# A change to a kernel

A Trainium2 kernel in Tile. Each change is traced through the code before it is run; then its result is given, and at the end why.

## The inputs

From the reference program:

~~~python
D_MODEL = 1024
BATCH = 1
SEQ = 1024
DEPTH = 1
DEC_BATCH = 8
DEC_SEQ = 8
PAST_LEN = 2048
PAGE_SIZE = 128
N_HEADS = 8
Q_LORA = 384
KV_LORA = 256
NOPE_DIM = 128
ROPE_DIM = 64
V_DIM = D_MODEL // N_HEADS
D_CONV = D_MODEL
CONV_W = 3
D_FF = 4 * D_MODEL
Q_BLOCK = 128
ROPE_THETA = 10000.0
EPS = 1e-6
ATTN_SCALE = (NOPE_DIM + ROPE_DIM) ** -0.5
IN_SPLITS = (Q_LORA, Q_LORA + KV_LORA, Q_LORA + KV_LORA + ROPE_DIM,
             Q_LORA + KV_LORA + ROPE_DIM + D_CONV,
             Q_LORA + KV_LORA + ROPE_DIM + 2 * D_CONV,
             Q_LORA + KV_LORA + ROPE_DIM + 3 * D_CONV)
D_IN = Q_LORA + KV_LORA + ROPE_DIM + 3 * D_CONV + 2 * D_MODEL
kernel_name = "hybrid_mla_shortconv_adaln_decoder_step"
_drawn_inputs = setup_inputs
def setup_inputs(seed: int = 0) -> dict:
    key = jax.random.key(seed)
    ks = jax.random.split(key, 24)
    n_pages = PAST_LEN // PAGE_SIZE
    n_used = DEC_BATCH * n_pages
    n_pool = (n_used * 5) // 4
    f32 = jnp.float32
    nrm = lambda k, s, sc: jax.random.normal(k, s, f32) * sc
    page_table = jax.random.permutation(ks[0], n_pool)[:n_used].reshape(DEC_BATCH, n_pages).astype(jnp.int32)
    return {
        "x_prompt": nrm(ks[1], (BATCH, SEQ, D_MODEL), 1.0),
        "x_sample": nrm(ks[2], (DEC_BATCH, DEC_SEQ, D_MODEL), 1.0),
        "cache_ckv": nrm(ks[3], (DEPTH, n_pool, PAGE_SIZE, KV_LORA), 1.0),
        "cache_krope": nrm(ks[4], (DEPTH, n_pool, PAGE_SIZE, ROPE_DIM), 1.0),
        "state_conv": nrm(ks[5], (DEPTH, DEC_BATCH, CONV_W - 1, D_CONV), 0.5),
        "page_table": page_table,
        "c_prompt": nrm(ks[6], (BATCH, D_MODEL), 1.0),
        "c_sample": nrm(ks[7], (DEC_BATCH, D_MODEL), 1.0),
        "w_ada": nrm(ks[8], (DEPTH, D_MODEL, 6 * D_MODEL), 0.5 * D_MODEL ** -0.5),
        "b_ada": nrm(ks[9], (DEPTH, 6 * D_MODEL), 0.02),
        "g_attn": 1.0 + nrm(ks[10], (DEPTH, D_MODEL), 0.02),
        "w_in": nrm(ks[11], (DEPTH, D_MODEL, D_IN), D_MODEL ** -0.5),
        "g_q": 1.0 + nrm(ks[12], (DEPTH, Q_LORA), 0.02),
        "w_q_b": nrm(ks[13], (DEPTH, Q_LORA, N_HEADS * (NOPE_DIM + ROPE_DIM)), Q_LORA ** -0.5),
        "g_kv": 1.0 + nrm(ks[14], (DEPTH, KV_LORA), 0.02),
        "w_kv_b": nrm(ks[15], (DEPTH, KV_LORA, N_HEADS * (NOPE_DIM + V_DIM)), KV_LORA ** -0.5),
        "conv_w": nrm(ks[16], (DEPTH, CONV_W, D_CONV), CONV_W ** -0.5),
        "w_o": nrm(ks[17], (DEPTH, D_MODEL, D_MODEL), D_MODEL ** -0.5),
        "g_mlp": 1.0 + nrm(ks[18], (DEPTH, D_MODEL), 0.02),
        "w_1": nrm(ks[19], (DEPTH, D_MODEL, D_FF), D_MODEL ** -0.5),
        "w_2": nrm(ks[20], (DEPTH, D_FF, D_MODEL), D_FF ** -0.5),
        "g_final": 1.0 + nrm(ks[21], (D_MODEL,), 0.02),
    }
def setup_inputs(seed=0):
    import zlib
    import numpy as np
    out = dict(_drawn_inputs(seed))
    spreads = {}
    factors = {'cache_ckv': 8.0,
     'cache_krope': 8.0,
     'g_q': 8.0,
     'w_q_b': 3.474,
     'g_kv': 2.911,
     'g_mlp': 6.673,
     'g_final': 7.713,
     'state_conv': 2.679}
    for name, (base, spread) in spreads.items():
        noise = np.random.default_rng([zlib.crc32(name.encode()), seed]).standard_normal(out[name].shape)
        drawn = base * np.exp(spread * noise) if base else spread * noise
        out[name] = __import__('jax').numpy.asarray(drawn.astype(out[name].dtype))
    for name, factor in factors.items():
        out[name] = (out[name] * factor).astype(out[name].dtype)
    return out
~~~

## The kernel

This version passes the check below. Parts that the changes do not touch are left out, as marked.

~~~python
from contextlib import ExitStack
import concourse.bass as bass
import concourse.tile as tile
from concourse import mybir
from concourse._compat import with_exitstack
from concourse.masks import make_identity
F32 = mybir.dt.float32
F32R = mybir.dt.float32r
I32 = mybir.dt.int32
AF = mybir.ActivationFunctionType
ALU = mybir.AluOpType
AX = mybir.AxisListType
PSUM = bass.MemoryType.PSUM
DRAM = bass.MemoryType.DRAM
P = 128
D = 1024
KT = D // P
TP = 1024
NSEQ = 8
NTOK = 8
NS = NSEQ * NTOK
T = TP + NS
CH = [(0, 364), (364, 362), (726, 362)]
NH = 8
QL = 384
CL = 256
FF = 4096
NPG = 16
PAST = 2048
NEWK = PAST + NS
EPS = 1e-6
SCALE = (128 + 64) ** -0.5
PG = 2
BK, BV = 3, 3
NB = 12
XL, XS = (0, 1), (2, 3)
RQ, RD = 2.5, 3.8
C_GA, C_GM, C_GF, C_GQ, C_GKV, C_CW, C_BADA = 0, 8, 16, 24, 27, 29, 53
NCV = 101
@with_exitstack
def hybrid_step(ctx, tc, xT, cT, wada, cvec, win, wqbs, wqn, wqr, wuk, wuv, wukT, wo, w1, w2,
                ktab, ntab, state, ptab, ropeT, ropeS, triM, decM,
                yT, ckvT, krT, convT):
    nc = tc.nc
    def pool(**k):
        if k.get("space") != DRAM:
            k["reuse_waits"] = "tile"
        return tc.tile_pool(**k)
    def scope():
        return ctx.enter_context(ExitStack())
    const = ctx.enter_context(pool(name="const", bufs=1))
    dram = ctx.enter_context(pool(name="dram", bufs=1, space=DRAM))
    def bc(ap, n):
        return ap.unsqueeze(len(ap.shape)).broadcast_to(list(ap.shape) + [n])
    def f(ap):
        return ap.bitcast(F32)
    def split(h, l, src, eng=None):
        nc.scalar.copy(h, src)
        (eng or nc.vector).tensor_tensor(l, src, f(h), ALU.subtract)
    def seqs(ap):
        return ap.rearrange("p (b t) -> p b t", t=NTOK)
    cv = const.tile([P, NCV], F32, name="cv")
    cin = const.tile([P, KT, 10], F32, name="cin")
    nc.sync.dma_start(cin, cT)
    nc.scalar.preload_act_table_set("natural_log_exp_and_others")
    ident = const.tile([P, P], F32, name="ident")
    make_identity(nc, ident)
    ones = const.tile([P, P], F32R, name="ones")
    nc.vector.memset(f(ones), 1.0)
    epsq = const.tile([P, 1], F32, name="epsq")
    nc.vector.memset(epsq, EPS)
    mod = const.tile([P, 24, 2, 10], F32, name="mod")
    cl = const.tile([P, KT, 64], F32R, name="cl")
    A1 = const.tile([P, KT, 10], F32, name="A1")
    A2 = const.tile([P, KT, 10], F32, name="A2")
    ga_d = dram.tile([NH, P, T], F32, name="ga_d")
    gbc_d = dram.tile([NH, P, T], F32, name="gbc_d")
    qa_d = dram.tile([P, 3, TP], F32, name="qa_d")
    ckv_d = dram.tile([P, 2, TP], F32, name="ckv_d")
    kr_d = dram.tile([P, TP], F32, name="kr_d")
    mg_d = dram.tile([NH, P, T], F32, name="mg_d")
    def load_w(wp, src, n=1024, eng=None):
        raw = wp.tile([P, 1024], F32, name="raw", tag="raw", bufs=2)
        nc.sync.dma_start(raw[:, :n], src)
        h = wp.tile([P, 1024], F32R, name="wh", tag="wh")
        l = wp.tile([P, 1024], F32R, name="wl", tag="wl")
        split(h[:, :n], l[:, :n], raw[:, :n], eng)
        return h, l
    def ones_sum(ps, ssum, wk, n):
        sh = wk.tile([P, 364], F32R, name="ssh", tag="ssh")
        sl = wk.tile([P, 364], F32R, name="ssl", tag="ssl")
        split(sh[:, :n], sl[:, :n], ssum)
        nc.tensor.matmul(ps[:, :n], ones, sh[:, :n], start=True, stop=False)
        nc.tensor.matmul(ps[:, :n], ones, sl[:, :n], start=False, stop=True)
    def rsqrt(r, ps, wk, n, C):
        y = wk.tile([P, 364], F32, name="rsy", tag="rsy")
        t = wk.tile([P, 364], F32, name="rst", tag="rst")
        nc.scalar.activation(y[:, :n], ps[:, :n], AF.Ln, bias=epsq, scale=1.0 / C)
        nc.scalar.activation(y[:, :n], y[:, :n], AF.Exp, scale=-0.5)
        nc.scalar.activation(t[:, :n], y[:, :n], AF.Square)
        nc.vector.scalar_tensor_tensor(t[:, :n], ps[:, :n], C * EPS, t[:, :n], ALU.add, ALU.mult)
        nc.vector.tensor_scalar(t[:, :n], t[:, :n], -0.5 / C, 1.5, ALU.mult, ALU.add)
        nc.vector.tensor_tensor(r, y[:, :n], t[:, :n], ALU.mult)
    def ada_load(wp, blk, eng=None):
        hs = []
        for q in range(2):
            h, l = load_w(wp, wada[blk, :, q * 1024:(q + 1) * 1024], 1024, eng if q else None)
            hs.append((h.rearrange("p (k n) -> p k n", k=4), l.rearrange("p (k n) -> p k n", k=4)))
        return hs
    def ada_mm(wk, mm, hs):
        ps = mm()
        i = 0
        for q in range(2):
            for k in range(4):
                for w in hs[q]:
                    nc.tensor.matmul(ps[:64, :256], cl[:, q * 4 + k, :], w[:, k, :],
                                     start=(i == 0), stop=(i == 15))
                    i += 1
        lo = wk.tile([10, 256], F32, name="adl", tag="adl", bufs=1)
        md = wk.tile([10, 256], F32, name="adm", tag="adm", bufs=1)
        nc.scalar.copy(lo, ps[32:42, :256])
        nc.vector.tensor_tensor(md, ps[0:10, :256], lo, ALU.add)
        return md
    def ada_fin(mm, blk, md):
        pt = mm()
        for s in range(2):
            nc.tensor.transpose(pt[:, s * 10:s * 10 + 10], md[:, s * P:(s + 1) * P], ident[:10, :10])
        b = cv[:, C_BADA + 2 * blk:C_BADA + 2 * blk + 2]
        nc.vector.tensor_tensor(mod[:, blk], pt[:, :20].rearrange("p (s c) -> p s c", s=2), bc(b, 10), ALU.add)
    def mod_split(uh, ul, x, r, A, B, c0, n, t, wk, pl=False):
        e = min(c0 + n, TP) - c0
        w = t[:, :e]
        nc.vector.scalar_tensor_tensor(w, x[:, :e], A[:, 0:1], r[:, :e], ALU.mult, ALU.mult)
        if pl:
            nc.scalar.activation(w, w, AF.Identity, bias=B[:, 0:1])
            split(uh[:, :e], ul[:, :e], w, nc.gpsimd)
        else:
            nc.scalar.activation(uh[:, :e], w, AF.Identity, bias=B[:, 0:1])
            nc.vector.scalar_tensor_tensor(ul[:, :e], w, B[:, 0:1], f(uh[:, :e]), ALU.add, ALU.subtract)
        if c0 + n > TP:
            s = wk.tile([P, NS], F32, name="mss", tag="mss")
            tt = nc.gpsimd.tensor_tensor
            tt(s, x[:, e:n], r[:, e:n], ALU.mult)
            tt(seqs(s), seqs(s), bc(A[:, 1:9], NTOK), ALU.mult)
            tt(seqs(s), seqs(s), bc(B[:, 1:9], NTOK), ALU.add)
            nc.scalar.copy(uh[:, e:n], s)
            tt(ul[:, e:n], s, f(uh[:, e:n]), ALU.subtract)
    uh, ul = [], []
    def ch_of(t, c0, n):
        return t[c0] if isinstance(t, dict) else t[:, c0:c0 + n]
    def mmk(ps, n, w, c0, k):
        a, b = w[0][:, k * P:(k + 1) * P], w[1][:, k * P:(k + 1) * P]
        h, l = ch_of(uh[k], c0, n), ch_of(ul[k], c0, n)
        nc.tensor.matmul(ps[:, :n], a, h, start=(k == 0), stop=False)
        nc.tensor.matmul(ps[:, :n], a, l, start=False, stop=False)
        nc.tensor.matmul(ps[:, :n], b, h, start=False, stop=(k == KT - 1))
    def mm24(ps, n, w, c0):
        for k in range(KT):
            mmk(ps, n, w, c0, k)
    pb = scope()
    upool = pb.enter_context(pool(name="upool", bufs=1))
    for k in range(KT):
        uh.append(upool.tile([P, T], F32R, name=f"uh{k}"))
        ul.append(upool.tile([P, T], F32R, name=f"ul{k}"))
    psm = pb.enter_context(pool(name="psm", bufs=4, space=PSUM))
    psx = pb.enter_context(pool(name="psx", bufs=1, space=PSUM, side="right"))
    wp = pb.enter_context(pool(name="wp", bufs=3))
    wk = pb.enter_context(pool(name="wk", bufs=2))
    gw = pb.enter_context(pool(name="gw", bufs=1))
    pdc = scope()
    dc = pdc.enter_context(pool(name="dc", bufs=1, side="right"))
    def mm():
        return psm.tile([P, 512], F32, name="mm", tag="mm")
    def aux(tag):
        return psx.tile([P, 512], F32, name=tag, tag=tag)
    turns = {}
    def rot(*tags):
        turns[tags] = turns.get(tags, -1) + 1
        return aux(tags[turns[tags] % len(tags)])
    convs = wk.tile([P, NH, 9, 2], F32, name="convs", bufs=1)
    qs = dc.tile([P, 3, P], F32R, name="qs")
    kch = dc.tile([P, 2, NS], F32R, name="kch")
    kcl = dc.tile([P, 2, NS], F32R, name="kcl")
    krs = dc.tile([P, NS], F32R, name="krs")
    natn_h = dc.tile([P, CL], F32R, name="natn_h")
    natn_l = dc.tile([P, CL], F32R, name="natn_l")
    pa = scope()
    wka = pa.enter_context(pool(name="wka", bufs=1))
    px = scope()
    xp = px.enter_context(pool(name="xp", bufs=1))
    r1 = gw.tile([P, T], F32, name="r1", tag="cg")
    ssum = gw.tile([P, T], F32, name="ssum", tag="bz")
    xk = []
    for k in range(KT):
        x = gw.tile([P, T], F32, name="x7", tag="z") if k == KT - 1 else xp.tile([P, T], F32, name=f"x{k}")
        nc.sync.dma_start(x[:, :CH[0][1]], xT[:, k, :CH[0][1]])
        xk.append(x)
    nc.sync.dma_start(cv, cvec)
    qraw = dc.tile([P, 2, 1024], F32, name="qraw", tag="QLt")
    raws = [qraw[:, 0], qraw[:, 1], dc.tile([P, 1024], F32, name="raw2", tag="QRt"),
            xp.tile([P, 1024], F32, name="raw3")]
    hl0 = dc.tile([P, 1024], F32R, name="wah", tag="OLh"), dc.tile([P, 1024], F32R, name="wal", tag="OLl")
    hls = [hl0, (uh[7], ul[7]), (uh[6], ul[6]), (uh[5], ul[5])]
    hq = {}
    def half(i):
        if i == 11:
            hls[3] = [gw.tile([P, 1024], F32R, name="w11", tag=t) for t in ("vb", "bz")]
        hl = hls[i % 4 if i < 14 else 17 - i if i == 14 else 0]
        h, l = (t[:, :1024] for t in hl)
        hq[-1] = nc.sync.dma_start(raws[i % 4], wada[i // 2, :, (i % 2) * 1024:(i % 2) * 1024 + 1024])
        split(h, l, raws[i % 4], nc.gpsimd if i % 2 else None)
        hq[i] = h.rearrange("p (k n) -> p k n", k=4), l.rearrange("p (k n) -> p k n", k=4)
    def rms_cols(dst, pt, wk, parts, n, C):
        st = list(range(0, n - P, P)) + [n - P]
        nb = len(st)
        for b, c in enumerate(st):
            for i, s in enumerate(parts):
                nc.tensor.matmul(pt[:, b:b + 1], s[:, c:c + P], f(ones)[:, :1], start=(i == 0), stop=(i == len(parts) - 1))
        y = wk.tile([P, 2, 9], F32, name="rcy", tag="rcy")
        r, t = y[:, 0, :nb], y[:, 1, :nb]
        nc.scalar.activation(r, pt[:, :nb], AF.Ln, bias=epsq, scale=1.0 / C)
        nc.scalar.activation(r, r, AF.Exp, scale=-0.5)
        nc.vector.tensor_tensor(t, r, r, ALU.mult)
        nc.vector.scalar_tensor_tensor(t, pt[:, :nb], C * EPS, t, ALU.add, ALU.mult)
        nc.vector.tensor_scalar(t, t, -0.5 / C, 1.5, ALU.mult, ALU.add)
        nc.vector.tensor_tensor(r, r, t, ALU.mult)
        for b, c in enumerate(st):
            e = 0 if b < nb - 1 else st[b - 1] + P - c
            dg = wk.tile([P, P], F32, name="rcd", tag="rcd", bufs=2)
            nc.vector.tensor_scalar(dg, ident, r[:, b:b + 1], None, ALU.mult)
            nc.tensor.matmul(dst(c + e, P - e), f(ones), dg[:, e:], start=True, stop=True)
    sg = gw.tile([P, KT, 10], F32, name="sg", tag="sgx", bufs=2)
    nc.scalar.activation(sg, cin, AF.Exp, scale=-1.0)
    nc.vector.tensor_scalar(sg, sg, 1.0, None, ALU.add)
    nc.vector.reciprocal(sg, sg)
    nc.vector.tensor_tensor(sg, sg, cin, ALU.mult)
# ... lines 237 to 241 left out
    sq = gw.tile([P, T], F32, name="sq", tag="vb")
    def x_stats(ci, pr, pt):
        c0, n = CH[ci]
        a = slice(c0, c0 + n)
        for k in range(KT):
            if k == 0:
                nc.scalar.activation(ssum[:, a], xk[k][:, a], AF.Square)
            else:
                nc.scalar.activation(sq[:, a], xk[k][:, a], AF.Square)
                nc.vector.tensor_tensor(ssum[:, a], ssum[:, a], sq[:, a], ALU.add)
        rms_cols(lambda c, w: pr[:, c:c + w], pt, wka, [ssum[:, a]], n, D)
        nc.scalar.copy(r1[:, a], pr[:, :n])
    def x_mod(ci, k):
        c0, n = CH[ci]
        a = slice(c0, c0 + n)
        x = xk[k][:, a]
        mod_split(uh[k][:, a], ul[k][:, a], x, r1[:, a], A1[:, k], mod[:, k, 1], c0, n, x, wk)
        for w, ps in zip(wq, accs[ci]):
            mmk(ps, n, w, c0, k)
# ... lines 261 to 263 left out
    for k in range(KT):
# ... lines 265 to 269 left out
        if k == KT - 2:
            half(15)
        if k in XL:
            ci = XL.index(k) + 1
            c0, n = CH[ci]
            with tc.issue_after(hq[-1].ins):
# ... lines 276 to 279 left out
        x_mod(0, k)
        if k in XS:
            x_stats(XS.index(k) + 1, aux("S"), aux("tp"))
        while XS[0] <= k and done[1] <= k:
            x_mod(1, done[1])
            done[1] += 1
# ... lines 286 to 291 left out
    rt = xp.tile([P, 2, T], F32, name="rt")
    nc.sync.dma_start(rt, ropeT)
    qa = xp.tile([P, 3, T], F32, name="qa")
    kv = xp.tile([P, 2, T], F32, name="kv")
    rows = {}
    def low_norm(dst, row, n_t, C, gcol):
        for c0, n in CH:
            ps = aux("o")
            ones_sum(ps, row[:, c0:c0 + n], wka, n)
            r = wka.tile([P, 364], F32, name="lr", tag="lr")
            rsqrt(r[:, :n], ps, wka, n, C)
            for j in range(n_t):
                nc.vector.scalar_tensor_tensor(dst[:, j, c0:c0 + n], dst[:, j, c0:c0 + n],
                                               cv[:, gcol + j:gcol + j + 1], r[:, :n], ALU.mult, ALU.mult)
    def low_part(kind, j, c0, n, ps):
        dst = (qa, kv)[kind]
        if (j, c0) == (0, 0):
            rows[kind] = gw.tile([P, T], F32, name="lsum", tag=("bz", "cg")[kind])
        row = rows[kind]
        nc.vector.tensor_copy(dst[:, j, c0:c0 + n], ps[:, :n])
        if j == 0:
            nc.scalar.activation(row[:, c0:c0 + n], ps[:, :n], AF.Square)
        else:
            sq = wka.tile([P, 364], F32, name="lsq", tag="lsq")
            nc.scalar.activation(sq[:, :n], ps[:, :n], AF.Square)
            nc.gpsimd.tensor_tensor(row[:, c0:c0 + n], row[:, c0:c0 + n], sq[:, :n], ALU.add)
    def low_tile(kind, j, w):
        for c0, n in CH:
            ps = mm()
            mm24(ps, n, w, c0)
            low_part(kind, j, c0, n, ps)
# ... lines 323 to 333 left out
    kr = gw.tile([P, T], F32, name="kr", tag="z")
# ... lines 335 to 355 left out
    QLt = dc.tile([P, 2, 4, 2, 2, 64], F32R, name="QLt", tag="QLt")
    QRt = dc.tile([P, 4, 2, 2, 64], F32R, name="QRt", tag="QRt")
    pti = dc.tile([P, NSEQ * NPG], I32, name="pti")
    nc.gpsimd.dma_start(pti, ptab.broadcast_to([P, NSEQ * NPG]))
    pid = dc.tile([P, 1], I32, name="pid")
# ... lines 361 to 363 left out
    dm = dc.tile([P, 4, NS], F32, name="dm")
    nc.sync.dma_start(dm, decM)
    st = wk.tile([P, NH, NSEQ, 2], F32, name="st", bufs=1)
    nc.sync.dma_start(st, state)
    ptn = dc.tile([P, 4, 64], F32R, name="ptn")
    nc.vector.memset(f(ptn), 0.0)
    OLh = dc.tile([P, 2, NH, NSEQ, NTOK], F32R, name="OLh", tag="OLh")
    OLl = dc.tile([P, 2, NH, NSEQ, NTOK], F32R, name="OLl", tag="OLl")
    ms = wk.tile([P, NH, NS], F32, name="ms", bufs=1)
    def score_add(dst, ps, s, n):
        lo = wk.tile([P, 256], F32, name="dlo", tag="qlo")
        a = slice(s * 64, s * 64 + 64)
        b = slice(64 - s * 64, 128 - s * 64)
        nc.scalar.copy(lo[a, :n], ps[b, :n])
        nc.vector.tensor_tensor(dst[a], ps[a, :n], lo[a, :n], ALU.add)
    pq = scope()
    qp = pq.enter_context(pool(name="qp", bufs=1))
    def queries():
        qt = qp.tile([64, 1536], F32, name="qt")
        rs = qp.tile([64, 2, 32], F32, name="rs")
# ... lines 384 to 394 left out
        qd = qp.tile([64, NH, 2, 64], F32, name="qd")
# ... lines 396 to 398 left out
        ta = qp.tile([64, NH, 32], F32, name="ta")
        tb = qp.tile([64, NH, 32], F32, name="tb")
# ... lines 401 to 404 left out
        ta = qp.tile([64, NH, 32], F32, name="ta2")
        tb = qp.tile([64, NH, 32], F32, name="tb2")
# ... lines 407 to 410 left out
        def put(dst, ps):
            src = ps.rearrange("p (h j s t) -> p s j h t", h=NH, s=2, t=NTOK)
            for s in range(2):
                for j in range(4):
                    hd = dst[:, j, s, s].rearrange("p (h t) -> p h t", t=NTOK)
                    ld = dst[:, j, s, 1 - s].rearrange("p (h t) -> p h t", t=NTOK)
                    split(hd, ld, src[:, s, j])
# ... lines 418 to 420 left out
        qnh = qp.tile([P, 512], F32R, name="qnh")
        qnl = qp.tile([P, 512], F32R, name="qnl")
# ... lines 423 to 447 left out
    NG_ = NPG // PG
    def gather(dst, tab, i):
        nc.gpsimd.indirect_dma_start(out=dst, out_offset=None, in_=tab,
                                     in_offset=bass.IndirectOffsetOnAxis(ap=pti[:, i:i + 1], axis=0))
    def load_k(j, s, g):
        raw = ds.tile([P, PG, 384], F32, name="kraw", tag="kraw", bufs=BK)
        for i in range(PG):
            gather(raw[:, i], ktab, (2 * j + s) * NPG + g * PG + i)
        kh = ds.tile([P, PG, 384], F32R, name="kh", tag="kh", bufs=2)
        kl = ds.tile([P, PG, 256], F32R, name="kl", tag="kl", bufs=2)
        nc.scalar.copy(kh, raw)
        nc.vector.tensor_tensor(kl, raw[:, :, :256], f(kh[:, :, :256]), ALU.subtract)
        nc.vector.tensor_tensor(kh[64:, :, 256:], raw[64:, :, 256:], f(kh[64:, :, 256:]), ALU.subtract)
        return kh, kl
    def load_v(j, s, g):
        raw = ds.tile([P, PG, CL], F32, name="nraw", tag="nraw", bufs=BV)
        if s is None:
            nc.sync.dma_start(raw, wuv[j].rearrange("p (c n) -> p c n", c=2))
        else:
            for i in range(PG):
                gather(raw[:, i], ntab, (2 * j + s) * NPG + g * PG + i)
        nh = ds.tile([P, PG, CL], F32R, name="nh", tag="nh", bufs=2)
        nl = ds.tile([P, PG, CL], F32R, name="nl", tag="nl", bufs=2)
        split(nh, nl, raw)
        return nh, nl
    def q_of(j, s):
        a = [QLt[:, c, j, s].rearrange("p a n -> p (a n)") for c in range(2)]
        return a[0], a[1], QRt[:, j, s].rearrange("p a n -> p (a n)")
    def score5(o, q, k0h, k0l, k1h, k1l, kr_):
        nc.tensor.matmul(o, q[0], k0h, start=True, stop=False)
        nc.tensor.matmul(o, q[0], k0l, start=False, stop=False)
        nc.tensor.matmul(o, q[1], k1h, start=False, stop=False)
        nc.tensor.matmul(o, q[1], k1l, start=False, stop=False)
        nc.tensor.matmul(o, q[2], kr_, start=False, stop=True)
    def decode():
# ... lines 483 to 485 left out
        def more_k():
            if klist:
                kq.append(load_k(*klist.pop(0)))
        def more_v():
            if vlist:
                vq.append(load_v(*vlist.pop(0)))
        def p_t(Pp, g):
            pt = rot("tp", "S")
            for i in range(PG):
                k = g * PG + i
                nc.tensor.transpose(pt[:, i * P:(i + 1) * P], Pp[:, k * P:(k + 1) * P], ident)
            PT = ds.tile([P, PG, 4, 64], F32R, name="PT", tag="PT", bufs=2)
            src = pt[:, :PG * P].rearrange("p (g s n) -> p g s n", g=PG, s=2)
            nc.scalar.copy(PT[:, :, 0::3], src)
            nc.vector.tensor_tensor(PT[:, :, 1:3], src, f(PT[:, :, 0::3]), ALU.subtract)
            return PT
        more_k()
        yield
        for j in range(4):
            Pp = ds.tile([P, NEWK], F32, name="Pp", tag="Pp")
# ... lines 506 to 520 left out
            mx = wk.tile([P, 1], F32, name="dmx", tag="dmx")
            nc.vector.reduce_max(mx, Pp, AX.X)
            nc.vector.tensor_scalar(mx, mx, -SCALE, None, ALU.mult)
            sm = wk.tile([P, 1], F32, name="dsm", tag="dsm")
            nc.scalar.activation(Pp, Pp, AF.Exp, bias=mx, scale=SCALE, accum_out=sm)
            rc = wk.tile([P, 1], F32, name="drc", tag="drc")
# ... lines 527 to 540 left out
            for g in range(NG_):
                PT = PTn
# ... lines 543 to 554 left out
            O = ds.tile([P, CL], F32, name="O", tag="O")
# ... lines 556 to 584 left out
    NV = TP + 2 + NSEQ * (NTOK + 2)
    NZ = NV - 2
    def tail(c0, n):
        return min(c0 + n, TP) - c0
    def gate_tile(hd, i, w, sh):
        if i == 0:
            sh["vb"] = gw.tile([P, NV], F32, name="vb", tag="vb")
            sh["z"] = gw.tile([P, NV], F32, name="z", tag="z")
            sh["cg"] = gw.tile([P, T], F32, name="cg", tag="cg")
# ... lines 594 to 598 left out
        if i == 2:
            sh["bz"] = gw.tile([P, T], F32, name="bz", tag="bz")
        bz = sh.get("bz")
        for c0, n in CH:
# ... lines 603 to 615 left out
            else:
                sg = gw.tile([P, 364], F32, name="sgx", tag="sgx", bufs=2)
# ... lines 618 to 632 left out
        def load(it):
            hd, i = it
            return ada_load(wp, 8 + hd) if i is None else load_w(wp, win[6 + 5 * hd + i])
# ... lines 636 to 653 left out
    def merge(main, side, rate):
        owed = 0.0
        for _ in side:
            owed += 1
            while owed >= rate:
                owed -= rate
                next(main, None)
# ... lines 661 to 672 left out
    def load_s(src, n, tag, bufs):
        raw = wpc.tile([P, 512], F32, name="raw", tag="raw", bufs=2)[:, :n]
        nc.sync.dma_start(raw, src)
        h = wpc.tile([P, n], F32R, name="h" + tag, tag="h" + tag, bufs=bufs)
        l = wpc.tile([P, n], F32R, name="l" + tag, tag="l" + tag, bufs=bufs)
        split(h, l, raw, nc.gpsimd)
        return h, l
    def w_pair(hp):
        return load_s(wqr[hp], 384, "wr", 1), load_s(wuv[hp], 512, "wv", 1)
    def w_head(hd):
        return load_s(wqn[hd], 384, "wn", 2), load_s(wuk[hd], 256, "wk", 2)
    w_p, w_h = {}, {}
    def load_t(pl, src, j):
        h = pl.tile([P, TP], F32R, name=f"lh{j}")
        l = pl.tile([P, TP], F32R, name=f"ll{j}")
        for a in (slice(0, 512), slice(512, 1024)):
            raw = wpc.tile([P, 512], F32, name="raw", tag="raw", bufs=2)
            nc.sync.dma_start(raw, src[:, a])
            split(h[:, a], l[:, a], raw)
        return h, l
    rt2 = apc.tile([P, 2, TP], F32, name="rt2")
# ... lines 694 to 709 left out
    gas = gw.tile([P, NH, NS], F32, name="gas", tag="cg")
    gbcs = gw.tile([P, NH, NS], F32, name="gbcs", tag="bz")
# ... lines 712 to 724 left out
    def mmc():
        return psm2.tile([P, 512], F32, name="mm", tag="mm")
    tri = wc.tile([P, P], F32, name="tri", bufs=1)
# ... lines 728 to 732 left out
    HB = 512
    stks, vs, qk = {}, {}, {}
    def proj(ps, w, mh, ml, c0):
        K = len(mh)
        for k in range(K):
            a, b = w[0][:, k * P:(k + 1) * P], w[1][:, k * P:(k + 1) * P]
            nc.tensor.matmul(ps, a, mh[k][:, c0:c0 + HB], start=(k == 0), stop=False)
            nc.tensor.matmul(ps, a, ml[k][:, c0:c0 + HB], start=False, stop=False)
            nc.tensor.matmul(ps, b, mh[k][:, c0:c0 + HB], start=False, stop=(k == K - 1))
    def u_rope(hp, c0):
        if c0 == 0:
            stks[hp] = [wc.tile([P, TP], F32R, name=f"stk{s}", tag=f"stk{s}") for s in range(2)]
        stk = stks[hp]
        ps = mmc() if hp else psS.tile([P, 2, 512], F32, name="S", tag="S")[:, 0]
        proj(ps, w_p[hp][0], qah, qal, c0)
        q = wr.tile([P, HB], F32, name="qro", tag="qro")
# ... lines 749 to 754 left out
    def u_v(hp, kb2):
        vh, vl = vs[hp, kb2] = [wc.tile([P, 2, 256], F32R, name=x_, tag=x_, bufs=6) for x_ in ("vh", "vl")]
# ... lines 757 to 768 left out
    def tpc():
        return psm2.tile([P, 4, P], F32, name="tp", tag="tp")
    def u_qk(hd, which, c0):
        if (which, c0) == (0, 0):
            qk[hd] = [wc.tile([P, TP], F32R, name=x_, tag=x_) for x_ in ("qh", "ql", "kh", "kl")]
        h, l = qk[hd][2 * which:2 * which + 2]
        ps = mmc() if hd or which == 0 else tpc().rearrange("p a n -> p (a n)")
        if which == 0:
            proj(ps, w_h[hd][0], qah, qal, c0)
        else:
            proj(ps, w_h[hd][1], ckh, ckl, c0)
        cs = slice(c0, c0 + HB)
        split(h[:, cs], l[:, cs], ps)
    def units_pair(hp):
        return [lambda c=c: u_rope(hp, c) for c in (0, HB)] + [lambda b=b: u_v(hp, b) for b in range(4)]
    def units_head(hd):
        return [lambda a=a, c=c: u_qk(hd, a, c) for a in (0, 1) for c in (0, HB)]
    def s_tile(hd, i):
# ... lines 787 to 792 left out
        S = psS.tile([P, 2, 512], F32, name="S", tag="S")
# ... lines 794 to 804 left out
        mx = wc.tile([P, 1], F32, name="mx", tag="mx", bufs=3)
        nc.vector.reduce_max(mx, sv, AX.XY)
        nc.vector.tensor_scalar(mx, mx, -SCALE, None, ALU.mult)
        Pt = wc.tile([P, TP], F32, name="Pt", tag="Pt", bufs=3)
        sm = wc.tile([P, 1], F32, name="sm", tag="sm", bufs=3)
        nc.scalar.activation(Pt[:, :n].rearrange("p (e w) -> p e w", e=ne), sv, AF.Exp,
                             bias=mx, scale=SCALE, accum_out=sm)
        rc = wc.tile([P, 1], F32, name="rc", tag="rc", bufs=3)
# ... lines 813 to 815 left out
    def t_tile(i, Pt, PT):
        u = i % 2
        for b0 in range(0, i + 1, 4):
            nb = min(4, i + 1 - b0)
            if b0 // 4 >= len(PT):
                PT.append([wc.tile([P, 4, 256], F32R, name=x_, tag=x_, bufs=3) for x_ in ("PTh", "PTl")])
            h, l = PT[b0 // 4]
            tp = tpc()
            for b in range(nb):
                nc.tensor.transpose(tp[:, b], Pt[:, (b0 + b) * P:(b0 + b + 1) * P], ident)
            dst = slice(u * P, (u + 1) * P)
            split(h[:, :nb, dst], l[:, :nb, dst], tp[:, :nb])
    def av(hd, m, PT):
        cs = slice(m * 256, (m + 1) * 256)
        ga = wc.tile([P, 256], F32, name="ga", tag="ga")
        gb = wc.tile([P, 256], F32, name="gb", tag="gb", bufs=1)
# ... lines 832 to 843 left out
        mg = wc.tile([P, 256], F32, name="mg", tag="mg", bufs=1)
# ... lines 845 to 855 left out
    def u_tiles(k, pl, c0, n):
        return [pl.tile([P, n], F32R, name=f"u{x_}{k}_{c0}", tag=f"u{x_}{k}_{c0}", bufs=1) for x_ in "hl"]
    def residual(k, ps, gsel, c0, n):
        g = mod[:, 16 + k, gsel]
        e = tail(c0, n)
        x = x1[k][c0]
        nc.vector.scalar_tensor_tensor(x[:, :e], ps[:, :e], g[:, 0:1], x[:, :e], ALU.mult, ALU.add)
        if e < n:
            t = wk.tile([P, NS], F32, name="rs_", tag="rs_", bufs=2)
            nc.vector.tensor_tensor(seqs(t), seqs(ps[:, e:n]), bc(g[:, 1:9], NTOK), ALU.mult)
            nc.gpsimd.tensor_tensor(x[:, e:], x[:, e:], t, ALU.add)
    def w_next(hp, un=None):
        if un:
            un()
        w_p[hp] = w_pair(hp)
# ... lines 871 to 873 left out
    NT_ = NH * 8
    for t in range(NT_):
        hd, i = divmod(t, 8)
        if i == 0:
# ... lines 878 to 889 left out
            else:
# ... lines 891 to 901 left out
                def f_ada(b):
# ... lines 903 to 908 left out
                    for k in range(KT):
                        if k % 4 == b % 4 and k < KT - 1:
                            raw = wkd.tile([P, n0], F32, name="mraw", tag="mraw", bufs=2)
                            nc.sync.dma_start(raw, mg_d[k, :, :n0])
                            split(uh[k][0], ul[k][0], raw)
                        if k % 4 == b % 4:
                            x1[k][0] = w0.tile([P, n0], F32, name=f"x1_{k}_0")
# ... lines 916 to 919 left out
                def f_wo(o):
                    if fins:
                        fins.pop(0)()
                    wos.append(load_w(wpd, wo[(o + 2) % KT]))
                    ps = mmc()
                    mm24(ps, n0, wos[o], 0)
                    residual(o, ps, 0, 0, n0)
# ... lines 927 to 935 left out
        if i % 2 == 1:
            pend = (hd, i // 2, PT)
            PT = []
# ... lines 939 to 951 left out
    def mm():
        return psm.tile([P, 512], F32, name="mm", tag="mm")
    for k in range(KT):
        raw = mr.tile([P, T - cr], F32, name="mrest", tag="mrest")
# ... lines 956 to 959 left out
    for k in range(KT):
        for c0, n in CH[1:]:
            x1[k][c0] = x1p.tile([P, n], F32, name=f"x1_{k}_{c0}")
            nc.sync.dma_start(x1[k][c0], xT[:, k, c0:c0 + n])
    ssum = {c0: x1p.tile([P, n], F32, name=f"ssum_{c0}") for c0, n in CH}
    def sq_acc(k, c0, n, eng):
        a = ssum[c0]
        if k == 0:
            nc.scalar.activation(a, x1[k][c0], AF.Square)
        else:
            sq = wk.tile([P, 364], F32, name="sq2", tag="sq2", bufs=2)
            nc.scalar.activation(sq[:, :n], x1[k][c0], AF.Square)
            eng.tensor_tensor(a, a, sq[:, :n], ALU.add)
# ... lines 973 to 975 left out
    def wo_tile(o, w, c0, n):
        ps = mm()
        mm24(ps, n, w, c0)
        residual(o, ps, 0, c0, n)
        sq_acc(o, c0, n, nc.gpsimd if o < KT - 1 else nc.vector)
# ... lines 981 to 988 left out
    def stats(c0, n):
        ps = mm()
        ones_sum(ps, ssum[c0], wk, n)
        r = wk.tile([P, 364], F32, name="r2", tag="r3", bufs=2)
        rsqrt(r[:, :n], ps, wk, n, D)
        return r
    def norm2(r, c0, n):
        for k in range(KT):
            t = wk.tile([P, 364], F32, name="u2", tag="u2", bufs=2)
            h, l = u2[k][0][c0], u2[k][1][c0] = u_tiles(k, upool if c0 else w0, c0, n)
            mod_split(h, l, x1[k][c0], r, A2[:, k], mod[:, 8 + k, 1], c0, n, t, wk, k % 2 == 1)
# ... lines 1000 to 1010 left out
    G = 2
    NG = FF // P // G
    def up_part(w, hh, hl_, c0, n):
        ps = mm()
        mm24(ps, n, w, c0)
        t = wh_.tile([P, 364], F32, name="hd", tag="hd")
        nc.scalar.activation(t[:, :n], ps[:, :n], AF.Relu)
        nc.gpsimd.tensor_tensor(t[:, :n], t[:, :n], t[:, :n], ALU.mult)
        split(hh[:, c0:c0 + n], hl_[:, c0:c0 + n], t[:, :n])
    def down_mm(ps, o, ws, hs, c0, n):
        for j, (w, h) in enumerate(zip(ws, hs)):
            a, b = (t[:, o * P:(o + 1) * P] for t in w)
            hh, hl_ = h
            nc.tensor.matmul(ps[:, :n], a, hh[:, c0:c0 + n], start=(j == 0), stop=False)
            nc.tensor.matmul(ps[:, :n], a, hl_[:, c0:c0 + n], start=False, stop=False)
            nc.tensor.matmul(ps[:, :n], b, hh[:, c0:c0 + n], start=False, stop=(j == len(ws) - 1))
    def down(ws, hs):
        for c0, n in CH:
            for o in range(KT):
                ps = mm()
                down_mm(ps, o, ws, hs, c0, n)
                residual(o, ps, 1, c0, n)
    def f_stats(last, c0, n):
        ps = mm()
        sh = wk.tile([P, 364], F32R, name="ssh", tag="ssh")
        sl = wk.tile([P, 364], F32R, name="ssl", tag="ssl")
        split(sh[:, :n], sl[:, :n], ssum[c0])
        nc.tensor.matmul(ps[:, :n], ones, sh[:, :n], start=True, stop=False)
        nc.tensor.matmul(ps[:, :n], ones, sl[:, :n], start=False, stop=False)
        for i, s in enumerate(last):
            nc.tensor.matmul(ps[:, :n], f(ones), s, start=False, stop=(i == 1))
        r = wk.tile([P, 364], F32, name="r3", tag="r3", bufs=2)
        rsqrt(r[:, :n], ps, wk, n, D)
        return r
    def f_out(r, c0, n):
        for k in range(KT):
            o = x1[k][c0]
            if k % 3 == 1:
                nc.gpsimd.tensor_tensor(o, o, r[:, :n], ALU.mult)
            else:
                nc.vector.scalar_tensor_tensor(o, o, cv[:, C_GF + k:C_GF + k + 1], r[:, :n], ALU.mult, ALU.mult)
            nc.sync.dma_start(yT[:, k, c0:c0 + n], o)
    def down_last(ws, hs):
        late = None
        for c0, n in CH[::-1]:
            for o in range(KT):
# ... lines 1057 to 1060 left out
                sq = ssum[c0] if o == 0 else wk.tile([P, 364], F32, name="sq2", tag="sq2", bufs=2)[:, :n]
# ... lines 1062 to 1074 left out
    def load_i(it):
        if it[0] == "u":
            return load_w(wp, w1[it[1] * G + it[2]])
        return [load_w(wp, w2[it[1] * G + j]) for j in range(it[2])]
    def h_tiles():
        return [wh_.tile([P, T], F32R, name=x_, tag=x_, bufs=2 * G) for x_ in ("hh", "hl")]
# ... lines 1081 to 1104 left out
def rope(nc, wk, dst, ps, rt, n):
    sw = wk.tile([P, 512], F32, name="rsw", tag="rsw", bufs=1)
    nc.vector.tensor_tensor(dst, ps[:, :n], rt[:, 0], ALU.mult)
    for b in range(4):
        o = b ^ 1
        nc.vector.tensor_tensor(sw[o * 32:o * 32 + 32, :n], ps[b * 32:b * 32 + 32, :n],
                                rt[b * 32:b * 32 + 32, 1], ALU.mult)
    nc.gpsimd.tensor_tensor(dst, dst, sw[:, :n], ALU.add)
def _layout(i):
    import numpy as np
    def tiles(w, n):
        K, N = w.shape
        return w.reshape(K // P, P, N // n, n).transpose(2, 1, 0, 3).reshape(N // n, P, -1)
    def vec(v):
        return v.reshape(-1, P).T
# ... lines 1120 to 1161 left out
    pos = np.concatenate([np.arange(TP), np.tile(PAST + np.arange(NTOK), NSEQ)]).astype(f32)
    ang = (inv[:, None] * pos[None]).astype(np.float64)
    cs, sn = np.cos(ang).astype(f32), np.sin(ang).astype(f32)
    a["ropeT"] = np.stack([np.tile(cs, (4, 1)), np.concatenate([sn, -sn, sn, -sn], 0)], 1)
# ... lines 1166 to 1178 left out
_INS = ['x_prompt', 'x_sample', 'cache_ckv', 'cache_krope', 'state_conv', 'page_table', 'c_prompt', 'c_sample',
        'w_ada', 'b_ada', 'g_attn', 'w_in', 'g_q', 'w_q_b', 'g_kv', 'w_kv_b', 'conv_w', 'w_o', 'g_mlp', 'w_1', 'w_2',
        'g_final']
_ORDER = ["xT", "cT", "wada", "cvec", "win", "wqbs", "wqn", "wqr", "wuk", "wuv", "wukT", "wo", "w1", "w2",
          "ktab", "ntab", "state", "ptab", "ropeT", "ropeS", "triM", "decM"]
_OUTS = [("yT", (P, KT, T)), ("ckvT", (P, 2, T)), ("krT", (64, T)), ("convT", (P, NH, 9, 2))]
def kernel(**inputs):
# ... lines 1186 to 1191 left out
    for name in _ORDER:
        arr = lay[name]
        arrays[f"in_{name}"] = arr
        args.append(nc.dram_tensor(f"in_{name}", arr.shape, mybir.dt.from_np(arr.dtype), kind="ExternalInput").ap())
    for name, shape in _OUTS:
        args.append(nc.dram_tensor(f"out_{name}", shape, F32, kind="ExternalOutput").ap())
# ... lines 1198 to 1210 left out
~~~

## The check

Each version is built for the chip and then run in the instruction-level simulator with its race detector on. The run must end, and the outputs must be finite and agree with the reference within bounds. A version can fail by a data race, a semaphore race, a deadlock, NaN or inf, wrong values, a read of memory that it has not written, or a refusal by the build. The simulator fills memory that was never written with NaN and refuses most reads of bytes that still belong to an earlier tile. Tile gives a tile its slot at its first write; tiles of one tag take their slots in the order in which the code first writes them, while other ready work may be reordered; a deadlock over slots is found when the kernel is built.

## Change 1, to the kernel above

~~~diff
--- before.py
+++ after.py
@@ -33,7 +33,7 @@
 PG = 2
 BK, BV = 3, 3
 NB = 12
-XL, XS = (0, 1), (2, 3)
+XL, XS = (1, 2), (3, 3)
 RQ, RD = 2.5, 3.8
 C_GA, C_GM, C_GF, C_GQ, C_GKV, C_CW, C_BADA = 0, 8, 16, 24, 27, 29, 53
 NCV = 101
~~~

### Trace

1. The diff has one hunk, one line. `XL, XS = (0, 1), (2, 3)` becomes `XL, XS = (1, 2), (3, 3)`. `XL` selects the trips of the `for k in range(KT)` loop that load x chunks 1 and 2 into the tiles of `xk`. `XS` selects the trips that call `x_stats` and the trip from which `x_mod(1, ...)` may run. Touched: the `xk` columns 364..726 and 726..1088, `ssum` (gw tag "bz"), `sq` ("vb"), `r1` ("cg") and the PSUM tags "S" and "tp". No shape changes.

2. The loads come first. `ci = XL.index(k) + 1` gives k=1 -> ci=1, c0=364, n=362, and k=2 -> ci=2, c0=726, n=362. At k=0 nothing is loaded now. Each chunk is still selected exactly once. The body under `with tc.issue_after(hq[-1].ins):` is partly left out, so the exact DMA lines are unseen.

3. Does the later load anchor on something missing? `hq[-1]` is assigned inside every `half(i)` call, and the unchanged prelude and loop call it; at k=1 it holds at least what it held at k=0. The edge it adds points from an already traced DMA to a later one, so no cycle comes from this.

4. Is chunk 1 read before it is loaded? `x_mod(0, k)` reads columns 0..364 only, which are loaded when `xk` is built. The first printed reader of chunk 1 is `x_stats(1, ...)` at k=3, traced after the k=1 load. The first `x_mod(1, 0)` follows it at k=3, because `while XS[0] <= k and done[1] <= k` has XS[0]=3. Trip k=3 does x_mod(1, 0..3), and k=4 to k=7 do one each. All eight are done, with `r1[:, 364:726]` written by `nc.scalar.copy(r1[:, a], pr[:, :n])` beforehand.

5. Now the statistics calls, by hand. The lines are `if k in XS:` and `x_stats(XS.index(k) + 1, aux("S"), aux("tp"))`. Before: k=2 -> index 0 -> x_stats(1); k=3 -> index 1 -> x_stats(2). After: k=0, 1, 2 are not in (3, 3). At k=3 the membership is true, and `(3, 3).index(3)` returns the first match, 0, so x_stats(1) runs. The `if` is entered once for that trip. k=4..7 do not match. Hence x_stats(2) is never reached through this line.

6. Who else writes `r1[:, 726:1088]`? `r1 = gw.tile([P, T], F32, name="r1", tag="cg")` has no memset. The only printed write is the copy at the end of `x_stats`, over `a = slice(c0, c0 + n)`. For ci=0 that is 0..364, for ci=1 it is 364..726. Lines 261 to 263 and 286 to 291 are left out; in the passing version the printed call at k=3 already supplied chunk 2, so nothing printed indicates a second source.

7. Who reads it? Chunk 2 must be modulated for `uh[k][:, 726:1088]`, since `low_tile` runs `mm24(ps, n, w, c0)` over every entry of `CH`, including (726, 362). In `x_mod(2, k)`, `mod_split` gets `r1[:, a]`: e = min(1088, 1024) - 726 = 298, and `nc.vector.scalar_tensor_tensor(w, x[:, :e], A[:, 0:1], r[:, :e], ALU.mult, ALU.mult)` multiplies by unwritten columns 726..1024. `tt(s, x[:, e:n], r[:, e:n], ALU.mult)` takes columns 1024..1088 for the 64 decode tokens. The call for chunk 2 itself sits in the left out lines.

8. What do those bytes hold? `r1` is the first tile of tag "cg" in pool `gw`, and no pool was closed before `gw` opened, so no earlier tile owned the slot. The bytes are never written, and the simulator fills such bytes with NaN. NaN times finite x is NaN, then `activation ... AF.Identity` puts it in `uh`, and the matmuls carry it to the q, kv and gate columns of chunk 2.

9. PSUM use: `aux("S")` and `aux("tp")` are each allocated once less. Both have one slot and later users simply find them freer; no wait loses its producer, since Tile derives waits from accesses. A deadlock does not arise from a removed use.

10. Weighing: the load shift is harmless. The duplicate 3 in `XS` drops the chunk 2 norm on every schedule. The outcome can be named as an unwritten read or as NaN; with NaN fill of a partly written tile, the first visible sign is expected to be NaN from the first x_mod(2, ...) vector instruction. The forecast is a failure by NaN.

Verdict before the run: it produces NaN or inf (chance of passing: 3 in 100).

### Result

The version read memory that it had not written, or went out of bounds.

~~~text
RuntimeError: Attempt to read data for sbuf tensor r1_133 (id: 38) accessed memory that's uninitialized
~~~

## Trying a fix

Step 5 found this fault, and steps 6 to 8 follow it: `r1_133` is the tile `r1`, whose columns 726..1088 lack their only printed writer. The repair must supply one statistics call per entry of `XS`. Moving chunk 2 to k=4 risks meeting the reuse of "vb" and "bz" in `half(11)`.

~~~diff
--- before.py
+++ after.py
@@ -279,6 +279,7 @@
         nc.vector.scalar_tensor_tensor(A1[:, k], mod[:, k, 0], 1.0, bc(cv[:, C_GA + k], 10), ALU.add, ALU.mult)
         x_mod(0, k)
-        if k in XS:
-            x_stats(XS.index(k) + 1, aux("S"), aux("tp"))
+        for xi, xs in enumerate(XS):
+            if xs == k:
+                x_stats(xi + 1, aux("S"), aux("tp"))
         while XS[0] <= k and done[1] <= k:
             x_mod(1, done[1])
~~~

At k=3 both entries match, so `x_stats(1)` and `x_stats(2)` write their columns of `r1` before the printed `x_mod(1, ...)` overwrites chunk 1 in place. Chunk 2 keeps its passing trip. The second pair of "S" and "tp" tiles waits for the first pair's last uses, which need nothing later. The later loads of `XL` stay. The remaining risk is a left-out line that relies on chunk 1 starting at k=2; it looks small. Chance of passing: 88 in 100.

The patched version passed the check.

The run passed with both entries of `XS` served at k=3, so the patch cures the fault; it was not run on a chip. The later loads of `XL` and the late statistics for chunk 1 are kept, and nothing of the change is given up. The cause's remark on `half(11)` at k=4, and the forecast's on chunk 1 starting at k=2, guess at left-out lines; no run tested k=4.

## Why change 1 failed

The code decides this. `index` returns the first match, so a repeated trip number in `XS` can select only one chunk, and membership in a tuple is true once per trip however often the number stands in it. Before the change the entries 2 and 3 were distinct, so each chunk had its own trip and its own index.

A chip would be harmed too (not run): nothing computes those norms, so leftover SBUF bytes would scale chunk 2 of the activations.

The trace in hindsight. The place was right, but the kind of failure was not: the forecast said NaN, and the simulator refused the read. Step 5 decided it, and steps 6 and 7 tied the lost call to `r1[:, 726:1088]`.

Step 10 is false: "the first visible sign is expected to be NaN". The run stopped at the read, so step 8's path of NaN through `uh` and the matmuls was not reached.

Steps 2, 3, 6 and 7 leaned on left-out lines, namely the load DMAs, the calls of `half`, any second writer of `r1` and the `x_mod(2, k)` call. The failing result fits the last two as steps 6 and 7 took them, though the message names no columns. The patched version keeps both `XL` and `XS` of the change and passes, which bears out that the load shift is harmless and that the lost call was the fault.

To carry over. When a tuple of trip numbers is both tested with `in` and decoded with `.index`, check that its entries are distinct and that every chunk still gets its call. If a lost call was the only writer of columns that a vector instruction reads later, expect this simulator to stop at the first such read of them.
